# A change to a kernel

A Trainium2 kernel in raw Bass. Each change is traced through the code before it is run; then its result is given, and at the end why.

## The inputs

From the reference program:

~~~python
D_MODEL = 1024
BATCH = 1
SEQ = 256
DEPTH = 2
HEAD_DIM = 64
N_Q_HEADS = 8
N_KV_HEADS = 2
GQA_GROUP = N_Q_HEADS // N_KV_HEADS
ATTN_WIDTH = N_Q_HEADS * HEAD_DIM
KV_WIDTH = N_KV_HEADS * HEAD_DIM
QKV_COLS = ATTN_WIDTH + 2 * KV_WIDTH
CONV_WIDTH = D_MODEL - ATTN_WIDTH
IN_COLS = QKV_COLS + 3 * CONV_WIDTH
D_FF = 2752
BLOCK = 128
WINDOW = 128
N_BUCKETS = 32
MAX_DISTANCE = 128
GRID_W = 64
ROPE_THETA = 10000.0
SHORT_K = 3
HYENA_EMB = 33
HYENA_FILTER_WIDTH = 64
HYENA_MIN_DECAY = math.log(1e-2) / 0.3
HYENA_MAX_DECAY = math.log(1e-2) / 1.5
EPS = 1e-6
NEG_INF = -1e30
N_EVEN = (DEPTH + 1) // 2
N_ODD = DEPTH // 2
DEPTH_2 = 1
MEM_LEN = 256
LRU_WIDTH = 512
LRU_BLOCKS = 8
LRU_BLOCK = LRU_WIDTH // LRU_BLOCKS
CONV_WIDTH_2 = 4
LRU_C = 8.0
MLA_HEADS = 8
QK_NOPE = 64
QK_ROPE = 32
QK_HEAD = QK_NOPE + QK_ROPE
V_DIM = 64
Q_LORA = 256
KV_LORA = 128
MLA_WIDTH = MLA_HEADS * V_DIM
Q_BLOCK = 128
MIX_WIDTH = LRU_WIDTH + MLA_WIDTH
OFF_Y = LRU_WIDTH
MEM_HEADS = 4
def setup_inputs(seed=0):
    out = dict(first_inputs(seed))
    for name, value in second_inputs(seed + 1).items():
        if name != "x":
            out[name + "_2"] = value
    return out
def setup_inputs(seed=0):
    import zlib
    import numpy as np
    out = dict(_drawn_inputs(seed))
    spreads = {}
    factors = {'rel_table': 3.23,
     'norm_g': 3.282,
     'a_qk_g': 8.0,
     'a_sink': 8.0,
     'b_conv_b': 7.248,
     'c_qk_g': 8.0,
     'd_conv_b': 4.168,
     'd_f_b1': 4.389,
     'd_f_b2': 4.673,
     'd_f_b3': 3.906,
     'd_f_freq': 7.364,
     'lru_b_a_2': 64.0,
     'lru_b_i_2': 64.0,
     'q_a_norm_2': 2.679,
     'mla_q_norm_2': 3.827,
     'mla_k_norm_2': 2.885,
     'mem_attn_norm_2': 8.0,
     'mem_norm_2': 8.0,
     'mem_q_norm_2': 8.0,
     'mem_k_norm_2': 8.0,
     'ffn_conv_b_2': 64.0,
     'lru_conv_b_2': 3.65,
     'lru_out_norm_2': 4.334,
     'mla_out_norm_2': 4.944,
     'ffn_norm_2': 8.0}
    for name, (base, spread) in spreads.items():
        noise = np.random.default_rng([zlib.crc32(name.encode()), seed]).standard_normal(out[name].shape)
        drawn = base * np.exp(spread * noise) if base else spread * noise
        out[name] = __import__('jax').numpy.asarray(drawn.astype(out[name].dtype))
    for name, factor in factors.items():
        out[name] = (out[name] * factor).astype(out[name].dtype)
    return out
~~~

## The kernel

This version passes the check below. Parts that the changes do not touch are left out, as marked.

~~~python
import math
import numpy as np
import concourse.bass as bass
from concourse import mybir
ACT = mybir.ActivationFunctionType
ALU = mybir.AluOpType
AXX = mybir.AxisListType.X
F32 = mybir.dt.float32
F32R = mybir.dt.float32r
I32 = mybir.dt.int32
P = 128
S = 256
D = 1024
KD = D // P
HD = 64
NFF = 22
UNIT = 8 * P
# ... lines 18 to 21 left out
PARTS = 4
HEAD_MODS = 6
PADL, PADR = 3, 3
PW = S + PADL + PADR
NPROJ = 19
# ... lines 27 to 33 left out
    at, out = 0, {}
# ... lines 35 to 38 left out
PARAM, N_PARAM = columns([
# ... lines 40 to 46 left out
CONST, N_CONST = columns([
    ("ones", P), ("ident", P), ("ind2", 8 * 16), ("ind1", 8 * 16), ("indt", 8 * P), ("swap", P), ("swap96", P), ("krsel", P),
    ("cf", 2 * S), ("sf", 2 * S), ("ci", 2 * S), ("si", 2 * S), ("cos", S), ("sin", S)])
BIAS, N_BIAS = columns([("rel_table", 8), ("onehot", 512), ("mask", 512)])
FILTER, N_FILTER = columns([("z", S), ("w1", 64), ("w2", 64), ("w3", 64), ("w4", 1024), ("decay", 2 * 512)])
# ... lines 52 to 58 stand in the diff
    for f, (a, b, late) in enumerate([(HEAD_MODS, 20, 1), (22, 34, 1), (34, 46, 0), (46, 48, 2)]):
        n = b - a
        ffns[f] = {(k * (NFF - 1)) // n: a + k for k in range(n)}
        for c, i in ffns[f].items():
            for r in range(MOD_ROWS):
                h = 2 * c + late + r
                rows.setdefault((f, h // 2, h % 2), []).append((i, r))
# ... lines 66 to 72 stand in the diff
    items = [(("mod", i), ITEM) for i in range(HEAD_MODS)]
    units = []
# ... lines 75 to 82 left out
    def proj(name, n):
        for k in range(0, n, 3):
            items.append(((name, k // 3), min(3, n - k) * UNIT))
            if name == "win0" and k + 3 in WIN_MODS:
                items.append((("mod", WIN_MODS[k + 3]), ITEM))
        units.extend(((name, j), (name, j // 3), UNIT * (j % 3)) for j in range(n))
# ... lines 89 to 101 left out
WEIGHTS = [name for name, _ in ITEMS if name[0] != "mod"]
PLACE = {name: i for i, name in enumerate(WEIGHTS)}
# ... lines 104 to 111 stand in the diff
        return "pool"
    if name[0] in ("wout0", "wout1") and name[1] < 3:
# ... lines 114 to 122 left out
    def mark(self, family, *key, n=1):
        self.now[family] = self.now.get(family, 0) + n
        assert (family, key) not in self.found, (family, key)
        self.found[family, key] = self.now[family]
        return self.sem(family), n
    def at(self, family, *key):
        if self.known is not None:
            return self.sem(family), self.known[family, key]
        return self.sem(family), 1
def build(nc, stream, param_d, const_d, bias_d, filter_d, x_d, mem_d, pos_d, c_d, out_d, known):
    sig = Signals(nc, known)
    mark, at = sig.mark, sig.at
    def sb(name, cols, dt=F32):
        return nc.alloc_sbuf_tensor(name, [P, cols], dt)
    ring = sb("ring", RING * ITEM)
    WH = sb("WH", PARTS * UNIT, F32R)
    WL = sb("WL", PARTS * UNIT, F32R)
    par, con = sb("par", N_PARAM), sb("con", N_CONST)
    def chunks(name, n, dt=F32):
# ... lines 142 to 147 stand in the diff
    KF = kf_flat.rearrange("p (a f c) -> p a f c", a=2, f=2)
    MIX = mix_flat.rearrange("p (c t) -> p c t", t=S)
    PR = sb("PR", NPROJ * PW)[:, :].rearrange("p (c t) -> p c t", t=PW)
    pr_flat = PR.rearrange("p c t -> p (c t)")
    scr = sb("scr", 2 * ITEM)
    knorm, cond = sb("knorm", 8), sb("cond", D)
# ... lines 154 to 160 stand in the diff
    V = att[:, 2048:3072].rearrange("p (t n) -> p t n", t=2)
    small = sb("small", 25)
    rates = sb("rates", 48)
    tmp = chunks("tmp", 2)
    G32 = tmp[:, 1, :]
# ... lines 166 to 171 stand in the diff
    sc = scr[:, 0:1024].rearrange("p (a q k) -> p a q k", a=2, q=2)
# ... lines 173 to 176 left out
    def prm(name, i=0, n=1, rows=P):
        a = PARAM[name][0] + i
        return par[0:rows, a:a + n]
# ... lines 180 to 182 left out
    def bst(name, rows=P):
# ... lines 184 to 190 left out
    def slot(name):
# ... lines 192 to 202 left out
        last = {}
# ... lines 204 to 221 left out
    def part(which, u, k, m=P):
        return which[:, (u % PARTS) * UNIT + k * m:(u % PARTS) * UNIT + (k + 1) * m]
# ... lines 224 to 233 left out
    body = slice(PADL, PADL + S)
# ... lines 235 to 262 left out
    HEADS = {
# ... lines 264 to 278 left out
    def gqa_head(h):
        lo = HD * (h % 2)
        return dict(q=PR[lo:lo + HD, h // 2, body], k=PR[lo:lo + HD, 4 + h // 4, body],
                    v=[V[:, t, HD * (h // 4):HD * (h // 4) + HD] for t in range(2)])
    def mla_head(h):
        return dict(q=q96[h], k=k96[h], v=[V[:, t, 64 * h:64 * h + 64] for t in range(2)])
# ... lines 285 to 309 stand in the diff
    X1 = scr4(0)
# ... lines 311 to 324 left out
    def first_unit(name):
        return UNIT_AT[name, 0]
# ... lines 327 to 330 left out
    def norm_parts(key):
        return lambda k: ("norm_high", key, k), lambda k: ("norm_low", key, k)
    def att_read(a, c):
        return ("mixed" if a == "m" else "low_att"), a, c
    ROPE_ORDER = {"c": (4, 0, 5, 1, 2, 3), "mq": range(8), "mk": range(8)}
    CONV_BANK = (3, 2, 0, 3)
    with nc.Block() as block:
        @block.sync
        def _(sp):
            sp.dma_start(par[:, :], param_d).then_inc(*mark("par_in", n=16))
            sp.dma_start(cond[:, :], c_d.partition_broadcast(P)).then_inc(*mark("c_in", n=16))
            sp.dma_start(con[:, 0:2 * P], const_d[:, 0:2 * P]).then_inc(*mark("ones_in", n=16))
            for name, n in ITEMS:
                if name[0] == "mod":
                    i = name[1]
# ... lines 346 to 351 stand in the diff
                            sp.wait_ge(*at("low_conv", l, 3))
                    sp.dma_start(mod_slots[k], stream[ITEM_AT[name], :, 0:n]).then_inc(sig.sem(f"mod_landed{k}"), 16)
                else:
                    i = PLACE[name]
                    if i == RING - 1:
                        sp.wait_ge(*at("mod_read", HEAD_MODS - 1))
                    if i >= RING:
                        for w in item_read(WEIGHTS[i - RING]):
                            sp.wait_ge(*at(*w))
                    sp.dma_start(slot(name), stream[ITEM_AT[name], :, 0:n])\
                        .then_inc(sig.sem(f"slot_landed{i % RING}"), 16)
                if name == ("ffn", 0, 3):
                    sp.dma_start(con[:, 2 * P:N_CONST], const_d[:, 2 * P:N_CONST]).then_inc(*mark("con_in", n=16))
                if name == ("mod", 1):
                    sp.dma_start(X, x_d).then_inc(*mark("x_in", n=16))
                if name == ("ffn", 0, 2):
                    sp.wait_ge(*at("mod_read", 4))
                    sp.dma_start(kf_flat[0:32, 0:N_BIAS], bias_d).then_inc(*mark("bias_in", n=16))
                    sp.dma_start(posi, pos_d.partition_broadcast(P)).then_inc(*mark("pos_in", n=16))
# ... lines 371 to 378 stand in the diff
                if name == ("ffn", 2, 1):
                    sp.wait_ge(*at("mod_read", MODS_OF[2][0] - 1))
                    sp.dma_start(scr[:, 0:N_FILTER], filter_d).then_inc(*mark("filter_in", n=16))
                if name == ("wout2", 2):
                    sp.wait_ge(*at("lru_out", 3))
                    sp.dma_start(memt, mem_d).then_inc(*mark("mem_in", n=16))
            for m in range(KD):
                sp.wait_ge(*at("x_added", "ffn4", m))
                sp.dma_start(out_d[:, m, :], X[:, m, :]).then_inc(*mark("out_stored", m, n=16))
            sp.wait_ge(*at("out_stored", KD - 1))
        @block.tensor
        def _(pe):
            reader = {}
            def take(b, *who):
                if b in reader:
                    pe.wait_ge(*at(*reader[b]))
                reader[b] = who
# ... lines 396 to 411 left out
            def norm_follows(k):
                def between(j):
                    if j == 2:
                        take(6, "stat_root", k)
                    norm_sum_chunk(k, j - 2)
                return between
# ... lines 418 to 499 left out
            def filter_step(c):
# ... lines 501 to 520 left out
                if 16 <= c < 20:
                    a, f = (c - 16) // 2, c % 2
                    take(6 + f, "spectrum", a, f)
                    pe.wait_ge(*at("even_odd"))
                    for t in range(2):
# ... lines 526 to 561 stand in the diff
                r, n, o = N["rows"], len(N["src"]), N["base"]
                take(6, "head_root", k)
                pe.wait_ge(*at("head_squared", k))
                for j in range(n):
                    last = pe.matmul(bank[6][o:o + 16, 0:S], cst(N["ind"], 16 * j, 16, r), head_sq(k, j),
                                     start=(j == 0), stop=(j == n - 1))
                last.then_inc(*mark("head_sum", k))
            def head_spread(k):
                N = HEADS[k]
                r, o = N["rows"], N["base"]
                pe.wait_ge(*at("head_rstd", k))
                for j in range(len(N["src"])):
                    b = head_bank(k, j)
# ... lines 575 to 581 stand in the diff
                for i, j in enumerate(ROPE_ORDER[k]):
                    take(i % 4, "turned_sin", k, j)
# ... lines 584 to 590 stand in the diff
                    hd = A["heads"][h]
                    take(4 + h % 2, *(("scored", a, h) if A["sink"] else ("exped", a, h)))
                    for w in waits(h):
# ... lines 594 to 596 left out
                                         hd["k"], start=True, stop=True)
# ... lines 598 to 609 stand in the diff
                scores(1)
                for h in range(n):
# ... lines 612 to 614 left out
                    for t in range(2):
                        for u in range(2):
# ... lines 617 to 643 stand in the diff
                            pe.wait_ge(*at("z_ready"))
# ... lines 645 to 657 left out
                    def convolve(h):
                        if h == 0:
                            spectrum(1)
                        if 3 <= h < 7:
# ... lines 662 to 667 left out
                                                 cst("ci" if a2 == 0 else "si", f * S, S), start=(i == 0), stop=(i == 3))
# ... lines 669 to 675 stand in the diff
            w = slot(("lru", 0)).rearrange("p (d g c m) -> p d g c m", d=2, g=2, c=4)
            m = slot(("mla", 0))
# ... lines 678 to 747 left out
        def _(act):
            rstd_read, hstd_read = [], []
            sq_read, cursor = [], [0, 0]
            def split_to(last):
                while cursor[0] <= min(last, len(UNITS) - 1):
                    u = cursor[0]
                    act.wait_ge(*landed(UNITS[u][1]))
                    if u >= PARTS:
                        act.wait_ge(*at(*unit_used(u - PARTS)))
                    act.activation(part_all(WH, u), raw(u), ACT.Copy).then_inc(*mark("high", u))
                    cursor[0] += 1
            def load_table(func):
                act.activation(small[:, 24:25], prm("eps"), func).then_inc(*mark("table", cursor[1]))
                act.wait_ge(*at("table", cursor[1]))
                cursor[1] += 1
# ... lines 763 to 844 left out
            def filter_step(c):
# ... lines 846 to 861 left out
                if 17 <= c < 21:
                    a, f = (c - 17) // 2, (c - 17) % 2
                    act.wait_ge(*at("spectrum_sum", a, f))
                    act.activation(KF[:, a, f, :], bank[6 + f], ACT.Copy).then_inc(*mark("spectrum", a, f))
            def copies(name, dst, ahead=PARTS - 1, between=lambda j: None):
                n = PROJ[name]["n"]
                u0 = first_unit(name)
                split_to(u0)
                for j in range(n):
                    if j % 2 == 0:
                        act.wait_ge(*at("product", name, j))
# ... lines 873 to 878 stand in the diff
                for j in range(n - 1):
                    split_to(u0 + j + PARTS)
                    between(j)
            def splits_and_norm(name, n, k):
                load_table(ACT.Sqrt)
                begin_squares(k)
                per = KD // n
                waits = added(name)
                def between(j):
                    for c in range(per * (j - 1), per * j):
                        if c >= 0:
                            square(k, c, waits)
# ... lines 891 to 895 left out
            def head_squares(k, waits):
# ... lines 897 to 906 left out
            def head_root(k):
                o = HEADS[k]["base"]
# ... lines 909 to 915 stand in the diff
            def attention(a, between=lambda h: None):
                A = ATT[a]
                n = len(A["heads"])
                def exps(h):
# ... lines 920 to 925 left out
                    for t in range(2):
                        src = sc[:, h % 2, t, :] if A["sink"] else bank[4 + h % 2][:, t * S:(t + 1) * S]
                        last = act.activation(pr[:, h % 2, t, :], src, ACT.Exp, bias=small[:, 2 * (h % 2) + t:2 * (h % 2) + t + 1],
                                              scale=1.0 if A["sink"] else A["scale"],
                                              accum_out=small[:, 4 + 2 * (h % 2) + t:5 + 2 * (h % 2) + t])
                    last.then_inc(*mark("exped", a, h))
                def leave(h):
                    per = P // A["dv"]
# ... lines 934 to 941 stand in the diff
                        exps(h + 1)
# ... lines 943 to 954 left out
            for l in range(2):
# ... lines 956 to 958 left out
                name, a = f"win{l}", "ac"[l]
                def between(j):
                    if j == 6:
# ... lines 962 to 974 stand in the diff
            def between(j):
                if j == 3:
                    squares_pair("cq", lambda c: [("dve_copied", "win2", 1), ("act_copied", "win2", 0)],
                                 "ckv", lambda c: [("act_copied", "win2", 2)])
                if j == 5:
                    roots("cq", "ckv")
# ... lines 981 to 1034 left out
            def between(j):
                if j == 1:
                    squares("mem", lambda c: [("mem_in",)])
                if j == 4:
                    root("mem")
# ... lines 1040 to 1042 left out
            def between(j):
                if j == 0:
                    squares("memx", added("wout2"))
                if j == 3:
                    head_squares("memk", [("dve_copied", "wmk", 3), ("act_copied", "wmk", 2)])
# ... lines 1048 to 1065 left out
        def _(pool):
# ... lines 1067 to 1071 left out
            def pool_conv(o, t, src, first, taps, w, b, done):
                tap = lambda k: src[:, first + k:first + k + S]
                ins = pool.tensor_scalar(o, tap(0), w(0), b, ALU.mult, ALU.add)
                for k in range(1, taps):
                    step(ins)
                    step(pool.tensor_scalar(t, tap(k), w(k), None, ALU.mult))
                    ins = pool.tensor_tensor(o, o, t, ALU.add)
# ... lines 1079 to 1111 left out
                        step(pool.tensor_tensor(h, h, LRU[1]["I"][:, c, :], ALU.add))
# ... lines 1113 to 1119 left out
        def _(dve):
            steps, cursor = [0], [0]
            def link(ins):
                steps[0] += 1
                ins.then_inc(*mark("dve_step", steps[0]))
                dve.wait_ge(*at("dve_step", steps[0]))
            def split_to(last):
                while cursor[0] <= min(last, len(UNITS) - 1):
                    u = cursor[0]
                    if low_engine(u) == "dve":
                        dve.wait_ge(*at("high", u))
                        dve.tensor_tensor(part_all(WL, u), raw(u), part_all(WH, u).bitcast(F32), ALU.subtract)\
                            .then_inc(*mark("low_dve", u))
                    cursor[0] += 1
# ... lines 1134 to 1159 left out
                    dve.scalar_tensor_tensor(o, N["src"][:, c, :], N["gain"][:, c:c + 1], norm_rstd(k),
                                             ALU.mult, ALU.mult).then_inc(*mark(*scaled(k, c)))
# ... lines 1162 to 1196 left out
            def add_x(stage, m, src, gate):
                if gate is None:
                    ins = dve.tensor_tensor(X[:, m, :], src, X[:, m, :], ALU.add)
                else:
                    ins = dve.scalar_tensor_tensor(X[:, m, :], src, gate[:, m:m + 1], X[:, m, :], ALU.mult, ALU.add)
                ins.then_inc(*mark("x_added", stage, m))
            def conv(o, src, first, taps, w, b, last=None):
                tap = lambda k: src[:, first + k:first + k + S]
                link(dve.tensor_scalar(o, tap(0), w(0), b, ALU.mult, ALU.add))
                for k in range(1, taps):
                    ins = dve.scalar_tensor_tensor(o, tap(k), w(k), o, ALU.mult, ALU.add)
                    if k < taps - 1 or last is None:
                        link(ins)
                    else:
                        ins.then_inc(*mark(*last))
            def ffn(f):
# ... lines 1213 to 1252 left out
                gate = None
                if f < 4:
                    dve.wait_ge(*at("ada_gate", f // 2, 2 * (f % 2)))
                    gate = adav[:, 3 * (f // 2) + 2 * (f % 2), 1, :]
# ... lines 1257 to 1290 left out
            def filter_step(c):
# ... lines 1292 to 1299 left out
                if 8 <= c < 12:
                    a, t = (c - 8) // 2, c % 2
                    dve.wait_ge(*at("filter", a, t))
                    ins = dve.tensor_tensor(h_dec[:, a, t, :], bank[6 + t], fst("decay", 512 * t, 512), ALU.mult)
# ... lines 1304 to 1315 left out
            def copies(name, dst, ahead=PARTS - 1, between=lambda j: None):
                n = PROJ[name]["n"]
                u0 = first_unit(name)
                split_to(u0)
                for j in range(n):
                    if j % 2 == 1:
                        dve.wait_ge(*at("product", name, j))
                        dve.tensor_copy(dst(j), src_of(name, j)).then_inc(*mark("dve_copied", name, j))
                    split_to(min(u0 + j + PARTS, u0 + n - 1 + ahead))
                    between(j)
            def resid(name, gate, between=lambda m: None):
                u0, per = first_unit(name), PROJ[name]["per"]
                split_to(u0 + PARTS - 1)
                for m in range(KD):
                    dve.wait_ge(*at("product", name, m))
                    add_x(name, m, bank[m % 4][:, 0:S], gate)
                    if m < KD - 1 and m % per == per - 1:
# ... lines 1333 to 1346 stand in the diff
                    dve.wait_ge(*at("head_spread", k, j | 1))
                    dve.scalar_tensor_tensor(s, s, N["gain"][j], head_bank(k, j)[0:N["rows"], (j % 2) * S:(j % 2 + 1) * S],
                                             ALU.mult, ALU.mult).then_inc(*mark("head_normed", k, j))
            def rope(k):
                cos, sin, _, r = ROPES[k]
                order = ROPE_ORDER[k]
# ... lines 1353 to 1365 left out
            def attention(a, between=lambda h: None):
                A = ATT[a]
                n = len(A["heads"])
                per = P // A["dv"]
                def neg(h):
                    return small[:, 2 * (h % 2):2 * (h % 2) + 2]
                def maxima(h):
# ... lines 1373 to 1376 left out
                    if A["sink"]:
                        for t in range(2):
                            ins = dve.scalar_tensor_tensor(sc[:, h % 2, t, :], bank[4 + h % 2][:, t * S:(t + 1) * S], A["scale"],
# ... lines 1380 to 1383 left out
                        ins = dve.tensor_scalar(neg(h), mx, prm("sink", h), -1.0, ALU.max, ALU.mult)
                    else:
                        link(dve.tensor_reduce(mx, bank[4 + h % 2].rearrange("p (q k) -> p q k", q=2), AXX, ALU.max))
                        ins = dve.tensor_scalar(neg(h), mx, -A["scale"], None, ALU.mult)
                    ins.then_inc(*mark("negmax", a, h))
                def low(c):
# ... lines 1390 to 1396 stand in the diff
                    if h + 1 < n:
# ... lines 1398 to 1420 left out
            for l in range(2):
                if l == 0:
                    norm_parts_of(("sub", 0, 0))
                else:
                    norm(("sub", 1, 0))
                ffn(2 * l)
# ... lines 1427 to 1458 stand in the diff
                        c = (j - 7) % 4
                        o = (MIX[:, 4 + c, :], X1[:, c, :], VH[:, c, :])[(j - 7) // 4]
                        conv(o, PR[:, j, :], PADL - 1, 3, lambda k: prm("dconv_w", 12 * k + j - 7), prm("dconv_b", j - 7))
                    def between(j):
                        if j == 10:
                            head_inverse("c")
                        if j == 12:
                            head_scale("c")
                        if j >= 12:
                            short_conv(j - 1)
                        if j >= 16:
                            z_mul(j - 16)
# ... lines 1471 to 1476 left out
                    def convolved(h):
                        if h < 2:
                            dve.wait_ge(*at("z_spectrum", h))
                            zc, zs = bank[2 * h], bank[2 * h + 1]
                            kc, ks = KF[:, 0, h, :], KF[:, 1, h, :]
# ... lines 1482 to 1505 left out
            def between(j):
                if j == 7:
                    for k in ("cq", "ckv"):
                        norm(k)
                if 5 <= j < 9:
                    c = j - 5
                    dve.wait_ge(*at(*copied("win2", 4 + c)))
                    conv(LRU[0]["X"][:, c, :], PR[:, c, :], 0, 4, lambda k: prm("lconv_w", 4 * k + c),
                         prm("lconv_b", c), last=("lru_in", c))
# ... lines 1515 to 1521 left out
                link(dve.tensor_tensor(L["I"], L["I"], L["X"], ALU.mult))
# ... lines 1523 to 1589 left out
def constants():
    con = np.zeros((P, N_CONST), np.float32)
# ... lines 1592 to 1621 left out
    rows = (np.arange(P) % 64) // 2
# ... lines 1623 to 1645 left out
def lay_out(i):
# ... lines 1647 to 1651 left out
    for n, src in (("a", "a_qk_g"), ("c", "c_qk_g")):
        for k, what in enumerate(("qg", "kg")):
            put_p(f"{n}_{what}", np.tile(f[src][0, k], 2)[:, None])
    put_p("sink", np.tile(f["a_sink"][0], (P, 1)))
    for name, src in (("bconv_w", "b_conv_w"), ("bconv_b", "b_conv_b"), ("dconv_w", "d_conv_w"), ("dconv_b", "d_conv_b"),
                      ("skip", "d_skip"), ("attn_norm", "attn_norm_2"), ("lconv_w", "lru_conv_w_2"),
                      ("lconv_b", "lru_conv_b_2"), ("l_ba", "lru_b_a_2"), ("l_bi", "lru_b_i_2"), ("l_lam", "lru_lambda_2"),
                      ("qa_norm", "q_a_norm_2"), ("kva_norm", "kv_a_norm_2"), ("lru_norm", "lru_out_norm_2"),
                      ("mla_norm", "mla_out_norm_2"), ("mem_attn_norm", "mem_attn_norm_2"), ("mem_norm", "mem_norm_2"),
                      ("memq_norm", "mem_q_norm_2"), ("memk_norm", "mem_k_norm_2"), ("ffn_norm", "ffn_norm_2"),
# ... lines 1662 to 1672 left out
    con, bi, fi = constants()
# ... lines 1674 to 1681 left out
    def ffn(n, w1, w3, w2):
# ... lines 1683 to 1685 left out
        for j in range(NFF + 1):
            rows = [a[:, j].reshape(P, -1), b[:, j].reshape(P, -1)] if j < NFF else []
            blocks["ffn", n, j] = np.concatenate(rows + ([c[j - 1]] if j else []), 1)
    def proj(name, w, per=3):
        a = chunked(w)
        for k in range(0, a.shape[1], per):
            blocks[name, k // per] = a[:, k:k + per]
    for l in range(2):
        for k in range(2):
# ... lines 1695 to 1701 stand in the diff
    gates = np.zeros((P, 2, 2, 4, P), np.float32)
    for d in range(2):
        for g, src in enumerate(("lru_w_a_2", "lru_w_i_2")):
# ... lines 1705 to 1722 left out
    turned = lambda a: np.ascontiguousarray(a[0].T.reshape(KD, P, S).transpose(1, 0, 2))
    return {"stream": stream, "params": par, "consts": con, "bias": bi, "filter": fi, "x": turned(f["x"]),
            "mem": turned(f["mem_2"]), "positions": f["positions_2"], "c": f["c"]}
def kernel(**inputs):
    import concourse.bacc as bacc
    from concourse.bass_utils import run_bass_kernel_spmd
# ... lines 1729 to 1735 stand in the diff
        known = build(nc, *args, out, known)
# ... lines 1737 to 1739 left out
~~~

## The check

Each version is built for the chip and then run in the instruction-level simulator with its race detector on. The run must end, and the outputs must be finite and agree with the reference within bounds. A version can fail by a data race, a semaphore race, a deadlock, NaN or inf, wrong values, a read of memory that it has not written, or a refusal by the build. The simulator fills memory that was never written with NaN and refuses most reads of bytes that still belong to an earlier tile.

## Change 1, to the kernel above

~~~diff
--- before.py
+++ after.py
@@ -52,7 +52,7 @@
 def mod_plan():
     slot = {i: i for i in range(HEAD_MODS)}
     slot.update({i: i % 4 for i in range(HEAD_MODS, 20)})
-    slot.update({20: 0, 21: 1})
+    slot.update({20: 0, 21: 4})
     slot.update({i: i % 4 for i in range(22, 34)})
     slot.update({i: 2 + i % 2 for i in range(34, 48)})
     ffns, rows = {}, {}
@@ -66,7 +66,7 @@
     win = {3: 20, 6: 21}
     for j, i in win.items():
         for r in range(MOD_ROWS):
-            rows.setdefault(("win0", j + r), []).append((i, r))
+            rows.setdefault(("win0", j - 2 + r), []).append((i, r))
     return slot, ffns, rows, win
 MOD_SLOT, MODS_OF, MOD_ROW_AT, WIN_MODS = mod_plan()
 def stream_plan():
@@ -104,8 +104,13 @@
 COLS = dict(ITEMS)
 ITEM_AT = {name: i for i, (name, _) in enumerate(ITEMS)}
 UNIT_AT = {name: i for i, (name, _, _) in enumerate(UNITS)}
+WIN0_ORDER = list(range(7)) + [k + c for c in range(4) for k in (11, 15, 7)]
+def conv_role(j):
+    return (j - 7) // 3, ("input", "factor", "gate")[(j - 7) % 3]
 def low_engine(u):
     name = UNITS[u][0]
+    if name[0] == "win0" and name[1] >= 7:
+        return "pool"
     if name[0] in ("w1", "w3", "w2"):
         return "pool" if name[0] == "w2" else "dve"
     if name[0] in ("win0", "win1") and name[1] >= 12:
@@ -142,6 +147,7 @@
         return sb(name, n * S, dt)[:, :].rearrange("p (c t) -> p c t", t=S)
     X = chunks("X", KD)
     XH, XL = chunks("XH", KD, F32R), chunks("XL", KD, F32R)
+    MH, ML = chunks("MH", KD, F32R), chunks("ML", KD, F32R)
     SQ = chunks("SQ", KD)
     kf_mix = sb("kf_mix", 2 * 2 * 512 + KD * S)[:, :]
     kf_flat, mix_flat = kf_mix[:, 0:2048], kf_mix[:, 2048:4096]
@@ -154,7 +160,7 @@
     modv = sb("modv", 144)
     adav = sb("adav", 2 * 3 * 16)[:, :].rearrange("p (i k c) -> p i k c", k=2, c=8)
     SG, GH, GL = chunks("SG", 2), chunks("GH", 2, F32R), chunks("GL", 2, F32R)
-    hstd, hrstd = sb("hstd", S), sb("hrstd", S)
+    hstd = sb("hstd", S)
     att = sb("att", ITEM)
     pr = att[:, 0:1024].rearrange("p (a q k) -> p a q k", a=2, q=2)
     pt = att[:, 1024:2048].rearrange("p (a k q) -> p a k q", a=2, k=2)
@@ -166,6 +172,8 @@
     mrope = chunks("mrope", 2)
     rel_line_d = nc.dram_tensor("rel_line", [8, 512], F32)
     bank = [nc.alloc_psum_tensor(f"bank{b}", [P, 512], F32)[:, :] for b in range(8)]
+    def halves(name):
+        return (MH, ML) if name in ("a", "wout0") else (XH, XL)
     mod_slots = [scr[:, 0:ITEM], scr[:, ITEM:2 * ITEM], pr_flat[:, 0:ITEM], att[:, :], kf_mix[:, 0:ITEM],
                  ring[:, (RING - 1) * ITEM:RING * ITEM]]
     rel = scr[:, ITEM:2 * ITEM].rearrange("p (h m) -> p h m", m=384)
@@ -285,25 +293,37 @@
     def mem_head(h):
         return dict(q=PR[:, h, body], k=MK[:, h, :], v=[V[:, t, P * h:P * h + P] for t in range(2)])
     ATT = {
-        "a": dict(heads=[gqa_head(h) for h in range(8)], dv=64, scale=HD ** -0.5, sink=True),
+        "a": dict(heads=[gqa_head(h) for h in range(8)], dv=64, scale=HD ** -0.5, sink=True, banks=(2, 3)),
         "c": dict(heads=[gqa_head(h) for h in range(8)], dv=64, scale=HD ** -0.5, sink=False),
         "m": dict(heads=[mla_head(h) for h in range(8)], dv=64, scale=96 ** -0.5, sink=False),
         "e": dict(heads=[mem_head(h) for h in range(4)], dv=P, scale=P ** -0.5, sink=False),
     }
+    def att_out(a, c):
+        return bank[att_bank(a, c)][:, 0:S]
+    def att_bank(a, c):
+        banks = ATT[a].get("banks", (0, 1, 2, 3))
+        return banks[c % len(banks)]
     PROJ = {name: dict(n=n, kc=KD, per=1) for name, n in
             (("win0", 19), ("win1", 19), ("win2", 12), ("wout0", 8), ("wout1", 8), ("wout2", 8), ("wmk", 4), ("wmq", 4))}
     PROJ["wmo"] = dict(n=8, kc=4, per=2)
+    def proj_bank(name, j):
+        return j % 2 if name == "win0" and j >= 8 else j % 4
     RESID = ("wout0", "wout1", "wout2", "wmo")
     def copied(name, j):
         if name in RESID:
             return "x_added", name, j
+        if name == "win0" and j >= 7:
+            c, role = conv_role(j)
+            return ("act_copied", name, j) if role == "input" else (f"conv_{role}", c)
         return ("act_copied" if j % 2 == 0 else "dve_copied"), name, j
     def src_of(name, j):
-        s = bank[j % 4][:, 0:S]
+        s = bank[proj_bank(name, j)][:, 0:S]
         return s.rearrange("p (t n) -> p t n", t=2) if name in ("win0", "win1") and j == 6 else s
     def proj_dst(name, j):
         if name == "win2":
             return PR[:, (j + 8) % 12, body]
+        if name == "win0" and j >= 7:
+            return PR[:, WIN0_ORDER[j], body]
         return V[:, :, 0:P] if name in ("win0", "win1") and j == 6 else PR[:, j, body]
     def scr4(i, n=4):
         return scr[:, i * S:(i + n) * S].rearrange("p (c t) -> p c t", t=S)
@@ -346,6 +366,9 @@
                     k = MOD_SLOT[i]
                     for p in [p for p in range(i) if MOD_SLOT[p] == k][-1:]:
                         sp.wait_ge(*at("mod_read", p))
+                    if i == WIN_MODS[6]:
+                        sp.wait_ge(*at("line_out"))
+                        sp.wait_ge(*at("pos_angle"))
                     for l in range(2):
                         if i == MODS_OF[2 * l + 1][0]:
                             sp.wait_ge(*at("low_att", "ac"[l], 3))
@@ -371,8 +394,8 @@
                 if name == ("ffn", 0, 14):
                     sp.wait_ge(*at("line_ready"))
                     sp.dma_start(rel_line_d.ap(), line).then_inc(*mark("line_out", n=16))
-                if name == ("win0", 6):
-                    sp.wait_ge(*at("mod_read", WIN_MODS[6]))
+                if name == ("win0", 2):
+                    sp.wait_ge(*at("mod_read", 17))
                     sp.wait_ge(*at("line_out"))
                     skew = bass.AP(rel_line_d, 1, [[1, P], [512, 8], [1, 384]])
                     sp.dma_start(rel, skew).then_inc(*mark("rel_in", n=16))
@@ -526,36 +549,47 @@
                         last = pe.matmul(bank[6 + f], cst("cf" if a == 0 else "sf", t * S + f * P, P),
                                          eo[:, a, t, :], start=(t == 0), stop=(t == 1))
                     last.then_inc(*mark("spectrum_sum", a, f))
-            def proj(name, high, low, between=lambda j: None):
+            def projection(name, high, low, order=None):
                 q = PROJ[name]
                 kc, per = q["kc"], q["per"]
-                def passes(j, parts):
+                high_x, low_x = halves(name)
+                def passes(j, parts, ks=None, last_ks=True):
                     u = UNIT_AT[name, j // per]
-                    blk, b = (j % per) * kc, j % 4
+                    blk, b = (j % per) * kc, proj_bank(name, j)
                     tokens = name in ("win0", "win1") and j == 6
                     for p in parts:
-                        w, x = {"hh": (WH, XH), "hl": (WH, XL), "lh": (WL, XH)}[p]
-                        if p == "hh":
+                        w, x = {"hh": (WH, high_x), "hl": (WH, low_x), "lh": (WL, high_x)}[p]
+                        opens = p == "hh" and (ks is None or ks[0] == order[0])
+                        if opens:
                             take(b, *copied(name, j))
                             pe.wait_ge(*at("high", u))
                         if p == "lh":
                             pe.wait_ge(*at(*low_of(u)))
                         for t in (range(2) if tokens else (0,)):
-                            for k in range(kc):
+                            for k in (ks or range(kc)):
                                 if j == 0 and p != "lh":
                                     pe.wait_ge(*at(*(high(k) if p == "hh" else low(k))))
-                                first, wk = p == "hh" and k == 0 and t == 0, part(w, u, blk + k)
+                                first, wk = opens and k == (ks or [0])[0] and t == 0, part(w, u, blk + k)
                                 lhs, rhs, o = (x[:, k, t * P:(t + 1) * P], wk, bank[b][:, t * P:(t + 1) * P]) if tokens \
                                     else (wk, x[:, k, :], bank[b][:, 0:S])
                                 last = pe.matmul(o, lhs, rhs, start=first, stop=(p == parts[-1] and k == kc - 1),
                                                  skip_group_check=True)
                     return last
-                for j in range(2):
-                    passes(j, ["hh", "lh"])
+                order = order or list(range(kc))
+                return passes
+            def proj_first(name, passes, groups=(None,)):
+                for ks in groups:
+                    for j in range(2):
+                        passes(j, ["hh", "lh"], ks)
                 for j in range(2):
                     passes(j, ["hl"]).then_inc(*mark("product", name, j))
-                for j in range(2, q["n"]):
-                    passes(j, ["hh", "hl", "lh"]).then_inc(*mark("product", name, j))
+            def unit(name, passes, j):
+                passes(j, ["hh", "hl", "lh"]).then_inc(*mark("product", name, j))
+            def proj(name, high, low, between=lambda j: None, groups=(None,)):
+                passes = projection(name, high, low, [k for g in groups for k in g or ()])
+                proj_first(name, passes, groups)
+                for j in range(2, PROJ[name]["n"]):
+                    unit(name, passes, j)
                     between(j)
             def head_sum(k):
                 N = HEADS[k]
@@ -575,7 +609,7 @@
                     if j % 2 == 0:
                         take(N.get("bank", 4) + j // 2, "head_normed", k, j + 1)
                     a = CONST["indt"][0] + P * j
-                    pe.matmul(b[0:r, (j % 2) * S:(j % 2 + 1) * S], con[o:o + 16, a:a + r], hrstd[o:o + 16, :],
+                    pe.matmul(b[0:r, (j % 2) * S:(j % 2 + 1) * S], con[o:o + 16, a:a + r], hstd[o:o + 16, :],
                               start=True, stop=True).then_inc(*mark("head_spread", k, j))
             def rope(k):
                 cos, sin, swap, r = ROPES[k]
@@ -584,7 +618,7 @@
                     pe.wait_ge(*at("head_normed", k, j))
                     pe.matmul(bank[i % 4][0:r, 0:S], swap, HEADS[k]["src"][j], start=True, stop=True)\
                         .then_inc(*mark("swapped", k, j))
-            def attention(a, waits, between=lambda h: None):
+            def attention(a, waits, between=lambda h: None, fill=lambda h, k: None):
                 A = ATT[a]
                 n = len(A["heads"])
                 def scores(h):
@@ -598,12 +632,12 @@
                     last.then_inc(*mark("scores", a, h))
                 def attend(h):
                     per = P // A["dv"]
-                    b, lo = (h // per) % 4, A["dv"] * (h % per)
+                    c, lo = h // per, A["dv"] * (h % per)
                     if h % per == 0:
-                        take(b, *att_read(a, h // per))
+                        take(att_bank(a, c), *att_read(a, c))
                     pe.wait_ge(*at("turned", a, h))
                     for u in range(2):
-                        last = pe.matmul(bank[b][lo:lo + A["dv"], 0:S], A["heads"][h]["v"][u], pt[:, h % 2, u, :],
+                        last = pe.matmul(att_out(a, c)[lo:lo + A["dv"], :], A["heads"][h]["v"][u], pt[:, h % 2, u, :],
                                          start=(u == 0), stop=(u == 1))
                     last.then_inc(*mark("attended", a, h))
                 scores(0)
@@ -617,27 +651,44 @@
                             last = pe.transpose(bank[6 + h % 2][:, u * S + t * P:u * S + (t + 1) * P],
                                                 pr[:, h % 2, t, u * P:(u + 1) * P], ident)
                     last.then_inc(*mark("probs_turned", a, h))
+                    fill(h, 0)
                     if h + 2 < n:
                         scores(h + 2)
+                    fill(h, 1)
                     if h > 0:
                         attend(h - 1)
+                    fill(h, 2)
                 attend(n - 1)
+            def win0_and_attention():
+                passes = projection("win0", *norm_parts(("sub", 0, 1)))
+                proj_first("win0", passes)
+                for j in range(2, 8):
+                    unit("win0", passes, j)
+                pe.wait_ge(*at("con_in"))
+                head_sum("a")
+                unit("win0", passes, 8)
+                head_spread("a")
+                unit("win0", passes, 9)
+                def fill(h, k):
+                    last = passes(10 + h, [("hh", "hl", "lh")[k]])
+                    if k == 2:
+                        last.then_inc(*mark("product", "win0", 10 + h))
+                attention("a", lambda h: [("head_normed", "a", 5)], fill=fill)
+                unit("win0", passes, 18)
             pe.wait_ge(*at("ones_in"))
             norm(("sub", 0, 0))
             for l in range(2):
                 ffn(2 * l)
                 a = "ac"[l]
                 def between(j):
-                    if l == 0 and j == 8:
-                        pe.wait_ge(*at("con_in"))
                     if j == 8:
                         head_sum(a)
                     if j == 11:
                         head_spread(a)
-                proj(f"win{l}", *norm_parts(("sub", l, 1)), between=between)
                 if l == 0:
-                    attention("a", lambda h: [("head_normed", "a", 5)])
+                    win0_and_attention()
                 else:
+                    proj(f"win{l}", *norm_parts(("sub", l, 1)), between=between)
                     for t in range(2):
                         take(4 + t, "z_copied", t)
                         if t == 0:
@@ -669,7 +720,8 @@
                             last.then_inc(*mark("conv_sum", c))
                     attention("c", lambda h: [("rotated", "c", h // 2), ("rotated", "c", 4 + h // 4)], convolve)
                 proj(f"wout{l}", lambda k: ("mixed", a, k) if k < 4 else ("high_conv", l, k - 4),
-                     lambda k: ("low_att", a, k) if k < 4 else ("low_conv", l, k - 4), between=norm_follows(("sub", l, 2)))
+                     lambda k: ("low_att", a, k) if k < 4 else ("low_conv", l, k - 4), between=norm_follows(("sub", l, 2)),
+                     groups=((4, 5, 6, 0, 1, 2), (7, 3)))
                 norm_end(("sub", l, 2), 6)
                 ffn(2 * l + 1)
             proj("win2", *norm_parts("attn2"), between=lambda j: norm_pair("cq", "ckv") if j == 4 else None)
@@ -873,6 +925,28 @@
                         act.activation(dst(j), src_of(name, j), ACT.Copy).then_inc(*mark("act_copied", name, j))
                     split_to(min(u0 + j + PARTS, u0 + n - 1 + ahead))
                     between(j)
+            def win0_copies():
+                u0 = first_unit("win0")
+                split_to(u0)
+                for j in range(7):
+                    if j % 2 == 0:
+                        win0_copy(j)
+                    split_to(u0 + j + PARTS)
+                    if j == 5:
+                        head_squares("a", [("dve_copied", "win0", 5), ("act_copied", "win0", 4)])
+                win0_copy(7)
+                split_to(u0 + 7 + PARTS)
+                head_root("a")
+                load_table(ACT.Exp)
+                split_to(u0 + 8 + PARTS)
+            def win0_copy(j):
+                act.wait_ge(*at("product", "win0", j))
+                act.activation(proj_dst("win0", j), src_of("win0", j), ACT.Copy).then_inc(*mark("act_copied", "win0", j))
+            def win0_with_head(h):
+                j = 9 + h
+                if conv_role(j)[1] == "input":
+                    win0_copy(j)
+                split_to(first_unit("win0") + j + PARTS)
             def splits(name, n, between):
                 u0 = first_unit(name)
                 split_to(u0 + PARTS - 1)
@@ -909,7 +983,7 @@
                 act.wait_ge(*at("head_sum", k))
                 for w in hstd_read[-1:]:
                     act.wait_ge(*at(*w))
-                hstd_read.append(("head_rstd", k))
+                hstd_read.append(("head_spread", k, len(HEADS[k]["src"]) - 1))
                 a = PARAM["eps"][0]
                 act.activation(hstd[o:o + 16, :], bank[6][o:o + 16, 0:S], ACT.Sqrt, bias=par[o:o + 16, a:a + 1],
                                scale=1.0 / HEADS[k]["width"]).then_inc(*mark("head_root", k))
@@ -934,8 +1008,8 @@
                     if h % per == per - 1:
                         c = h // per
                         act.wait_ge(*at("attended", a, h))
-                        o = PR[:, c, body] if a == "m" else XH[:, c, :]
-                        act.activation(o, bank[c % 4][:, 0:S], ACT.Copy).then_inc(*mark("mixed", a, c))
+                        o = PR[:, c, body] if a == "m" else halves(a)[0][:, c, :]
+                        act.activation(o, att_out(a, c), ACT.Copy).then_inc(*mark("mixed", a, c))
                 exps(0)
                 for h in range(n):
                     if h + 1 < n:
@@ -962,13 +1036,16 @@
                         head_squares(a, [("dve_copied", name, 5), ("act_copied", name, 4)])
                     if j == 9:
                         head_root(a)
-                copies(name, lambda j: proj_dst(name, j), between=between)
-                load_table(ACT.Exp)
-                if l == 1:
+                if l == 0:
+                    win0_copies()
+                    attention("a", win0_with_head)
+                else:
+                    copies(name, lambda j: proj_dst(name, j), between=between)
+                    load_table(ACT.Exp)
                     for t in range(2):
                         act.wait_ge(*at("z_turned", t))
                         act.activation(ZT[:, t, :], bank[4 + t], ACT.Copy).then_inc(*mark("z_copied", t))
-                attention(a)
+                    attention("c")
                 splits_and_norm(f"wout{l}", 8, ("sub", l, 2))
                 ffn(2 * l + 1)
             norm("attn2", added("ffn3"))
@@ -1333,14 +1410,15 @@
                         split_to(u0 + m // per + PARTS)
                     between(m)
             def split_conv(l, c):
-                dve.tensor_copy(XH[:, 4 + c, :], MIX[:, 4 + c, :]).then_inc(*mark("high_conv", l, c))
+                mh, ml = halves(f"wout{l}")
+                dve.tensor_copy(mh[:, 4 + c, :], MIX[:, 4 + c, :]).then_inc(*mark("high_conv", l, c))
                 dve.wait_ge(*at("high_conv", l, c))
-                dve.tensor_tensor(XL[:, 4 + c, :], MIX[:, 4 + c, :], XH[:, 4 + c, :].bitcast(F32), ALU.subtract)\
+                dve.tensor_tensor(ml[:, 4 + c, :], MIX[:, 4 + c, :], mh[:, 4 + c, :].bitcast(F32), ALU.subtract)\
                     .then_inc(*mark("low_conv", l, c))
             def head_inverse(k):
                 o = HEADS[k]["base"]
                 dve.wait_ge(*at("head_root", k))
-                dve.reciprocal(hrstd[o:o + 16, :], hstd[o:o + 16, :]).then_inc(*mark("head_rstd", k))
+                dve.reciprocal(hstd[o:o + 16, :], hstd[o:o + 16, :]).then_inc(*mark("head_rstd", k))
             def head_scale(k):
                 N = HEADS[k]
                 for j, s in enumerate(N["src"]):
@@ -1390,7 +1468,8 @@
                     if a == "m":
                         return
                     dve.wait_ge(*at("mixed", a, c))
-                    dve.tensor_tensor(XL[:, c, :], bank[c % 4][:, 0:S], XH[:, c, :].bitcast(F32), ALU.subtract)\
+                    mh, ml = halves(a)
+                    dve.tensor_tensor(ml[:, c, :], att_out(a, c), mh[:, c, :].bitcast(F32), ALU.subtract)\
                         .then_inc(*mark("low_att", a, c))
                 maxima(0)
                 for h in range(n):
@@ -1427,32 +1506,35 @@
                 norm(("sub", l, 1))
                 name = f"win{l}"
                 if l == 0:
-                    dve.wait_ge(*at("line_out"))
-                    def gated_conv(j):
-                        c = j - 15
-                        dve.wait_ge(*at("act_copied", name, j - j % 2))
-                        dve.wait_ge(*at("dve_copied", name, j - 1 + j % 2))
-                        link(dve.tensor_tensor(PR[:, 11 + c, body], PR[:, 11 + c, body], PR[:, j, body], ALU.mult))
-                        o = MIX[:, 4 + c, :]
-                        conv(o, PR[:, 11 + c, :], PADL - 1, 3, lambda k: prm("bconv_w", 4 * k + c), prm("bconv_b", c))
-                        link(dve.tensor_tensor(o, o, PR[:, 7 + c, body], ALU.mult))
-                    def between(j):
+                    u0 = first_unit(name)
+                    split_to(u0)
+                    for j in range(7):
+                        if j % 2 == 1:
+                            dve.wait_ge(*at("product", name, j))
+                            dve.tensor_copy(proj_dst(name, j), src_of(name, j)).then_inc(*mark("dve_copied", name, j))
+                        split_to(u0 + j + PARTS)
                         mod_rows("win0", j)
-                        if j == 10:
-                            head_inverse("a")
-                        if j == 12:
-                            head_scale("a")
-                        if j >= 17:
-                            gated_conv(j - 2)
-                    copies(name, lambda j: proj_dst(name, j), between=between)
-                    dve.wait_ge(*at("product", name, 18))
+                    head_inverse("a")
+                    head_scale("a")
+                    def conv_unit(j):
+                        c, role = conv_role(j)
+                        src, g, o = src_of(name, j), PR[:, 11 + c, :], MIX[:, 4 + c, :]
+                        if role == "factor":
+                            dve.wait_ge(*at("act_copied", name, j - 1))
+                            dve.wait_ge(*at("product", name, j))
+                            dve.tensor_tensor(g[:, body], g[:, body], src, ALU.mult).then_inc(*mark("conv_factor", c))
+                            dve.wait_ge(*at("conv_factor", c))
+                            conv(o, g, PADL - 1, 3, lambda k: prm("bconv_w", 4 * k + c), prm("bconv_b", c))
+                        if role == "gate":
+                            dve.wait_ge(*at("product", name, j))
+                            dve.tensor_tensor(o, o, src, ALU.mult).then_inc(*mark("conv_gate", c))
+                            dve.wait_ge(*at("conv_gate", c))
+                            split_conv(0, c)
+                    conv_unit(8)
                     dve.wait_ge(*at("rel_in"))
-                    def rest(h):
-                        if h < 2:
-                            gated_conv(17 + h)
-                        elif h < 6:
-                            split_conv(0, h - 2)
-                    attention("a", rest)
+                    attention("a", lambda h: conv_unit(9 + h))
+                    conv_unit(17)
+                    conv_unit(18)
                 else:
                     def short_conv(j):
                         dve.wait_ge(*at(*copied(name, j)))
@@ -1695,7 +1777,10 @@
             ffn(2 * l + k, f["ffn_w1"][l, k], f["ffn_w3"][l, k], f["ffn_w2"][l, k])
         w = f["w_in"][l]
         k0, k1 = w[:, 512:576], w[:, 576:640]
-        proj(f"win{l}", np.concatenate([w[:, :512], k0, k0, k1, k1, w[:, 640:]], 1))
+        w = np.concatenate([w[:, :512], k0, k0, k1, k1, w[:, 640:]], 1)
+        if l == 0:
+            w = w.reshape(D, 19, P)[:, WIN0_ORDER].reshape(D, 19 * P)
+        proj(f"win{l}", w)
         proj(f"wout{l}", f["w_out"][l])
     w = padded(f["w_in_2"][0], D, 12 * P)
     proj("win2", np.concatenate([w[:, 8 * P:], w[:, :8 * P]], 1))
@@ -1729,7 +1814,7 @@
     arrays = lay_out(inputs)
     known = None
     for _ in range(2):
-        nc = bacc.Bacc("TRN2", target_bir_lowering=False, num_devices=1, dynamic_dma_scratch_size=4096)
+        nc = bacc.Bacc("TRN2", target_bir_lowering=False, num_devices=1, dynamic_dma_scratch_size=256)
         args = [nc.dram_tensor(f"in_{n}", a.shape, mybir.dt.from_np(a.dtype), kind="ExternalInput").ap()
                 for n, a in arrays.items()]
         out = nc.dram_tensor("out", (P, KD, S), F32, kind="ExternalOutput").ap()
~~~

### Trace

1. The hunks in order.
- `mod_plan`: item 21 moves to slot 4; win0 mod rows come 2 units earlier.
- `WIN0_ORDER`, `conv_role` and `low_engine`: win0 units 7..18 are permuted, and their low halves go to Pool.
- New `MH`, `ML`; `hrstd` is gone.
- `halves`, `att_bank`, `proj_bank`, `copied`, `proj_dst`: names and banks for win0 and attention a.
- sync: new waits before mod 21; `rel` is loaded at win0 item 2.
- PE: `projection` with groups, `win0_and_attention`, and `fill`.
- ACT: `win0_copies`, `win0_with_head`, and the `hstd_read` wait.
- DVE: in-place reciprocal, `conv_unit`, `split_conv` on MH/ML.
- Host: weight permutation; scratch 4096 to 256.

2. Mod rows. `modv` has 144 columns for 48 items, so MOD_ROWS is 3. Keys are `j - 2 + r`: item 20 falls at j = 1, 2, 3 and item 21 at 4, 5, 6. DVE calls `mod_rows("win0", j)` for j in 0..6, so all six rows are consumed.

3. Slot 4 is `kf_mix[:, 0:3072]`. Does item 21 destroy live data? The bias table and line live near there. sync waits for `mod_read` of item 4, then `line_out`, then `pos_angle`. MIX chunks 4..7 begin at column 2048 + 4*256 = 3072, one past the slot, so conv outputs do not meet it. Where `pos_angle` is raised is left out.

4. The removed `dve.wait_ge(*at("line_out"))` stood before the DVE writes to MIX. `conv_unit(8)` now writes MIX[4] before the `rel_in` wait. DVE must already have read item 21 at j = 4, and its DMA is issued only after sync passed `line_out`. The order is carried through that landing.

5. `rel` occupies slot 1. Users of slot 1 before win0 are 1, 9, 13, 17; item 21 has left it. `sp.wait_ge(*at("mod_read", 17))` is the right last reader. The next user, 25, follows item 22, which waits for `low_att a 3`, after the last bias read. Item 22 itself goes to slot 2, PR columns 0..3071. After low_att a 3 DVE still reads chunk 14 (from column 3668) in `conv_unit(17)`; chunk 11 was used at unit 8. No overlap.

6. Permutation. Units 7, 8, 9 carry blocks 11, 15, 7; unit 16 carries 14, 17 carries 18, 18 carries 10. The input goes to `PR[:, 11 + c, body]`; factor multiplies it, conv follows, gate multiplies. That is the old product 11·15, conv, ·7. The host reshape uses the same order, while `tokens` j = 6 stays in place. Zeroing of the PR pads is in left-out lines.

7. Banks. Units 4..9 use 0, 1, 2, 3, 0, 1; from 10 on they alternate 0, 1. Attention a uses 4/5 for scores, 6/7 for transposes and 2/3 for outputs. `take` waits at unit 10 for conv_factor 0, unit 11 for conv_gate 0, unit 12 for act_copied 10, unit 18 for act_copied 16. Outputs c = 0, 1 wait for act_copied 6 and 7; c = 2 waits for low_att 0. wout0 j = 0 waits for conv_gate 3. Each opener names the previous reader, so no engine reads a bank while PE writes it.

8. Could the interleaving deadlock? PE head h, fill 0 opens unit 10+h and needs the reader of unit 8+h: DVE `conv_unit(9+(h-1))`, i.e. between(h-1), or ACT between(h-1) for an input. Those need product 8+h, finished in PE head h-2. Head 0: unit 8 precedes `head_spread`, then DVE scales and runs conv_unit(8). Head 3: unit 13 needs conv_factor 1 from DVE between(2), which needs product 11 from PE head 1 and act_copied 10 from ACT between(1). Head 7: unit 17 needs conv_gate 2 (unit 15), DVE between(6). All point backwards. What remains is where in the loop DVE calls `low(c)` and ACT calls `leave(h)`. PE attend(h-1) sits in head h behind fill 0. If they are called one iteration after their head, attended(1) is met in iteration 2 with no cycle, and attend(4) at PE head 5 finds low_att 0 done. Those calls are left out.

9. Weight splits. ACT `win0_copies` ends at u0+12; `win0_with_head(h)` splits to u0+13+h, needing product 9+h from PE head h-1 (product 9 precedes the loop). PE head h needs high u0+10+h, split three heads before. Part slots are freed by product marks: the final `lh` pass raises them for units 2 on, `hl` for 0 and 1. DVE's cursor skips Pool's units; Pool's own loop is left out.

10. Group order in wout0 and wout1. `opens` is true for ks = (4,5,6,0,1,2) in `hh` only, and `first` falls on k = 4. The group (7,3) accumulates. The `hl` pass covers all k without start. For j ≥ 2, ks is None, so opens is true and first is k = 0. The early `stop` on k = 7 is harmless on hardware: the Trainium skill's PSUM page says last_mm has no observable effect there. All 24 terms appear once.

11. MH/ML. ACT writes `halves(a)[0]` and DVE writes `ml` and `mh[:, 4+c]`; wout0 reads the same pair, waiting on mixed, high_conv, low_att, low_conv. win0 still reads XH/XL during attention, which is why the pair is separate. For "c" and wout1 both return XH/XL.

12. `hstd` in place: DVE raises `head_rstd` after the reciprocal, PE reads then raises head_spread, and ACT's next root waits on the last head_spread. A cycle would arise if PE placed the next root's consumer before this spread; later callers are left out.

13. Operands: the factor and gate instructions take one PSUM and one SBUF input on DVE, which is legal. Same-engine dependences carry waits: conv_factor, the links inside conv, conv_gate, high_conv. The Trainium skill's VectorE page demands such waits, and they are there.

14. Space: MH and ML add 16384 bytes; hrstd gives back 1024 and scratch 3840. Growth is 11520 bytes net, but RING and the PARAM columns are unseen, so no total can be formed. No printed line issues a Pool DMA that needs the scratch.

15. Weighing. No fault is established. The riskiest new access is the PE opening banks 0/1 inside attention; `take(b, *copied(name, j))` closes it. Residual risks are the unseen placement of `low`/`leave`, `pos_angle`, and space. The forecast is a pass.

Verdict before the run: it passes the check (chance of passing: 77 in 100).

### Result

The version passed the check. It also gave the right result on a Trainium2 chip.

## Why change 1 passed

A near version failed with a data race:

~~~text
PsumBankConflict: PSUM bank conflict (core 0): PE WRITE(bank3) and the earlier DVE READ(bank3) both use PSUM bank 3, partitions 0-31, and nothing orders them: the earlier instruction is DVE instruction #389 and engine PE is only synchronized with DVE instructions through #388.
Prior Instruction I-16750 : DVE TensorTensor wait:S[mixed]>=1 out=[dt.float32r@ML_set:[[2048, 128], [1, 256]]] in=[dt.float32@bank3_set:[[512, 128], [1, 256]], dt.float32@MH_set:[[2048, 128], [1, 256]]] op=AluOpType.subtract  update:S[low_att]++1
[cut]
~~~

From that version to this one:

~~~diff
--- before.py
+++ after.py
@@ -294,5 +294,5 @@
         return dict(q=PR[:, h, body], k=MK[:, h, :], v=[V[:, t, P * h:P * h + P] for t in range(2)])
     ATT = {
-        "a": dict(heads=[gqa_head(h) for h in range(8)], dv=64, scale=HD ** -0.5, sink=True, bank=3),
+        "a": dict(heads=[gqa_head(h) for h in range(8)], dv=64, scale=HD ** -0.5, sink=True, banks=(2, 3)),
         "c": dict(heads=[gqa_head(h) for h in range(8)], dv=64, scale=HD ** -0.5, sink=False),
         "m": dict(heads=[mla_head(h) for h in range(8)], dv=64, scale=96 ** -0.5, sink=False),
@@ -300,13 +300,13 @@
     }
     def att_out(a, c):
-        if "bank" in ATT[a]:
-            return bank[ATT[a]["bank"]][:, (c % 2) * S:(c % 2 + 1) * S]
-        return bank[c % 4][:, 0:S]
+        return bank[att_bank(a, c)][:, 0:S]
+    def att_bank(a, c):
+        banks = ATT[a].get("banks", (0, 1, 2, 3))
+        return banks[c % len(banks)]
     PROJ = {name: dict(n=n, kc=KD, per=1) for name, n in
             (("win0", 19), ("win1", 19), ("win2", 12), ("wout0", 8), ("wout1", 8), ("wout2", 8), ("wmk", 4), ("wmq", 4))}
     PROJ["wmo"] = dict(n=8, kc=4, per=2)
-    PROJ["win0"]["banks"] = 3
     def proj_bank(name, j):
-        return j % PROJ[name].get("banks", 4)
+        return j % 2 if name == "win0" and j >= 8 else j % 4
     RESID = ("wout0", "wout1", "wout2", "wmo")
     def copied(name, j):
@@ -634,11 +634,6 @@
                     per = P // A["dv"]
                     c, lo = h // per, A["dv"] * (h % per)
-                    if h % per == 0 and "bank" in A:
-                        if c == 0:
-                            take(A["bank"], *att_read(a, n // per - 1))
-                        if c >= 2:
-                            pe.wait_ge(*at(*att_read(a, c - 2)))
-                    elif h % per == 0:
-                        take(c % 4, *att_read(a, c))
+                    if h % per == 0:
+                        take(att_bank(a, c), *att_read(a, c))
                     pe.wait_ge(*at("turned", a, h))
                     for u in range(2):
~~~

Attention "a" now runs among win0 units 10 to 17, so output chunks, scores, transposes and projections share eight banks. The easiest break is an output bank: PE opens the next chunk while DVE still computes `low_att` from PSUM.

`banks=(2, 3)` with `banks[c % len(banks)]` puts consecutive chunks in different banks. `take(att_bank(a, c), *att_read(a, c))` makes c = 2 wait for `low_att` 0 and c = 3 for `low_att` 1. `return j % 2 if name == "win0" and j >= 8 else j % 4` keeps later units in banks 0 and 1; units 6 and 7, the last in banks 2 and 3, are covered by `act_copied` waits.

The near version put every chunk in bank 3, in alternating 256-column halves. After the `take` at c = 0 it waited only for `att_read(a, c - 2)`, from c = 2 on. No wait there ordered chunk c against the read of chunk c - 1. The message shows this: I-16750 subtracts from bank3 into ML and increments `low_att`, while PE is synchronized only through DVE #388, not #389. Likely the write is chunk 1 against `low_att` 0; the PE instruction is not printed. The deciding rule, from the Trainium skill's PSUM page and the message, is that ordering is owed per bank and quadrant, not per column range.

The trace in hindsight. The forecast was right. Step 7 decided it: it traced the `take` chain over banks 0/1 and 2/3, including c = 2 on `low_att` 0, though it omitted c = 3 on `low_att` 1. Step 15 named banks 0/1 as the riskiest access; the near version broke on the output bank instead, which step 7 had covered.

Step 2 inferred MOD_ROWS from `modv`. Steps 3, 8, 9, 12 and 14 left open `pos_angle`, the placement of `low`/`leave`, Pool's loop, later `hstd` callers and space. The pass settles that it builds, ends and has no race the simulator reports; the separate chip run gave the right result.

To carry over. When projections and attention outputs are interleaved over fewer PSUM banks, check that PE waits for the last reader of the whole bank before writing even its other column half, or gives consecutive chunks different banks and waits for a bank's last reader before it uses that bank again.
